# A change to a kernel

A Trainium2 kernel in raw Bass. Each change is traced through the code before it is run; then its result is given, and at the end why.

## The inputs

From the reference program:

~~~python
D_MODEL = 1024
BATCH = 1
SEQ = 2048
DEPTH = 1
SSM_HEADS = 16
SSM_HEAD_DIM = 64
SSM_INNER = SSM_HEADS * SSM_HEAD_DIM
SSM_GROUPS = 4
SSM_HEADS_PER_GROUP = SSM_HEADS // SSM_GROUPS
SSM_STATE = 128
SSM_CONV = 4
SSM_CHUNK = 128
SSM_CONV_DIM = SSM_INNER + 2 * SSM_GROUPS * SSM_STATE
ATTN_HEAD_DIM = 64
ATTN_SLOTS = 8
ATTN_PATTERNS = ((128, 1), (512, 4), (2048, 16))
ATTN_GROUPS = len(ATTN_PATTERNS)
ATTN_Q_WIDTH = ATTN_GROUPS * ATTN_SLOTS * ATTN_HEAD_DIM
ATTN_KV_WIDTH = ATTN_SLOTS * ATTN_HEAD_DIM
ATTN_BLOCK = 128
SC_WIDTH = 512
SC_CONV = 3
N_BRANCH = 3
NORM_EPS = 1e-6
SPLITS = (
    SSM_INNER,
    SSM_CONV_DIM,
    SSM_HEADS,
    ATTN_Q_WIDTH,
    ATTN_KV_WIDTH,
    ATTN_KV_WIDTH,
    ATTN_KV_WIDTH,
    SC_WIDTH,
    SC_WIDTH,
    SC_WIDTH,
    SC_WIDTH,
    N_BRANCH * D_MODEL,
)
IN_WIDTH = sum(SPLITS)
SPLIT_OFFSETS = tuple(int(o) for o in np.cumsum(SPLITS)[:-1])
kernel_name = "hybrid_ssd_dilated_attn_shortconv"
def setup_inputs(seed: int = 0) -> dict:
    key = jax.random.key(seed)
    ks = jax.random.split(key, 16)
    def nrm(k, shape, scale):
        return jax.random.normal(k, shape, jnp.float32) * scale
    x = nrm(ks[0], (BATCH, SEQ, D_MODEL), 1.0)
    norm_pre = 1.0 + nrm(ks[1], (DEPTH, D_MODEL), 0.05)
    norm_post = 1.0 + nrm(ks[2], (DEPTH, D_MODEL), 0.05)
    w_in = nrm(ks[3], (DEPTH, D_MODEL, IN_WIDTH), D_MODEL ** -0.5)
    ssm_conv_w = nrm(ks[4], (DEPTH, SSM_CONV, SSM_CONV_DIM), SSM_CONV ** -0.5)
    ssm_conv_b = nrm(ks[5], (DEPTH, SSM_CONV_DIM), 0.01)
    dt0 = jnp.exp(jax.random.uniform(ks[6], (DEPTH, SSM_HEADS), jnp.float32,
                                     math.log(1e-3), math.log(1e-1)))
    dt_bias = dt0 + jnp.log(-jnp.expm1(-dt0))
    a_log = jnp.log(jax.random.uniform(ks[7], (DEPTH, SSM_HEADS), jnp.float32, 1.0, 16.0))
    d_skip = 1.0 + nrm(ks[8], (DEPTH, SSM_HEADS), 0.05)
    ssm_norm = 1.0 + nrm(ks[9], (DEPTH, SSM_INNER), 0.05)
    sc_conv_w = nrm(ks[10], (DEPTH, SC_CONV, SC_WIDTH), SC_CONV ** -0.5)
    p_ssm = nrm(ks[11], (DEPTH, SSM_INNER, D_MODEL), SSM_INNER ** -0.5)
    p_attn = nrm(ks[12], (DEPTH, ATTN_KV_WIDTH, D_MODEL), ATTN_KV_WIDTH ** -0.5)
    p_sc = nrm(ks[13], (DEPTH, SC_WIDTH, D_MODEL), SC_WIDTH ** -0.5)
    w_out = nrm(ks[14], (DEPTH, D_MODEL, D_MODEL), D_MODEL ** -0.5)
    return {"x": x, "norm_pre": norm_pre, "norm_post": norm_post, "w_in": w_in,
            "ssm_conv_w": ssm_conv_w, "ssm_conv_b": ssm_conv_b, "dt_bias": dt_bias,
            "a_log": a_log, "d_skip": d_skip, "ssm_norm": ssm_norm, "sc_conv_w": sc_conv_w,
            "p_ssm": p_ssm, "p_attn": p_attn, "p_sc": p_sc, "w_out": w_out}
def setup_inputs(seed=0):
    import zlib
    import numpy as np
    out = dict(_drawn_inputs(seed))
    spreads = {}
    factors = {'ssm_conv_b': 6.037, 'd_skip': 9.164}
    for name, (base, spread) in spreads.items():
        noise = np.random.default_rng([zlib.crc32(name.encode()), seed]).standard_normal(out[name].shape)
        drawn = base * np.exp(spread * noise) if base else spread * noise
        out[name] = __import__('jax').numpy.asarray(drawn.astype(out[name].dtype))
    for name, factor in factors.items():
        out[name] = (out[name] * factor).astype(out[name].dtype)
    return out
~~~

## The kernel

This version passes the check below. Parts that the changes do not touch are left out, as marked.

~~~python
import itertools
from contextlib import ExitStack
import concourse.bass as bass
from concourse import mybir
F32 = mybir.dt.float32
F32R = mybir.dt.float32r
ALU = mybir.AluOpType
ACT = mybir.ActivationFunctionType
P = 128
SEQ, DM = 2048, 1024
KC = DM // P
TILES = SEQ // P
BANK = 512
SPANS = SEQ // BANK
HEADS, HDIM, GROUPS, STATE = 16, 64, 4, 128
SSM = HEADS * HDIM
HALF = SEQ // 2
GW = SSM // GROUPS
SLOTS, PATTERNS = 8, ((128, 1), (512, 4), (2048, 16))
KV = SLOTS * HDIM
PAIR = 2 * HDIM
OUT_W = HDIM + 1
SC = 512
# ... lines 24 to 31 left out
C_U = C_G + KV
C_B, C_C, C_GSC = C_U + SC, C_U + 2 * SC, C_U + 3 * SC
C_MERGE = C_U + 4 * SC
IN_W = C_MERGE + 3 * DM
# ... lines 36 to 52 left out
        return [self.sem(f"{name}{i}") for i in range(n)]
def wait_alone(eng, sem, value, carrier):
    eng.wait_ge(sem, value)
# ... lines 56 to 62 stand in the diff
B11, B21, B12, B22 = range(4)
PAD = 4
def columns(u):
    kind, i, _ = SETS[u]
    if kind == "sc":
        f = i // 2 * P
        return (C_B + f, C_GSC + f) if i % 2 else (C_U + f, C_C + f)
    first = {"z": C_Z, "xbc": C_XBC, "q": C_Q, "kv": C_Q + 3 * KV, "g": C_G, "gates": C_MERGE}[kind]
    return first + 2 * P * i, first + 2 * P * i + P
def stage_slots(u):
# ... lines 73 to 75 left out
    if kind == "sc":
# ... lines 77 to 80 left out
def stores_before(u, slot):
    return before(u, lambda x: stage_slots(x).get(slot, 0))
def posted_by_act(u):
    return {"z": 2, "g": 2, "q": 2, "xbc": 2, "sc": SETS[u][1] % 2, "kv": 0, "gates": 0}[SETS[u][0]]
def posted_by_dve(u):
    return {"z": 0, "g": 0, "q": 2, "xbc": 2, "sc": 2, "kv": 0, "gates": 0}[SETS[u][0]]
# ... lines 87 to 92 left out
def padded(kind):
    return kind in ("q", "xbc", "sc")
def projection_stage(nc, w, d, kept, wt, v, v_all, ident, eps, spare):
    BPREP, TSTEP, DT, CHAIN = 1, 9, (41, 44), 46
    with ExitStack() as stack:
        s = Scope(nc, stack)
        cleared, cleared_sems = s.cleared_sem, lambda name, n: [s.cleared_sem(f"{name}{i}") for i in range(n)]
        inner = s.sb("p_ops", [P, 2, 2, 4, BANK], F32R)
        raw_b = s.sb("p_rawb", [P, 2, KC, P])
        sums = s.sb("p_sums", [P, 4, BANK])
        stage = s.sb("p_stage", [P, 4, HALF])
# ... lines 104 to 113 left out
        raw = [wt["raw"][:, 0], wt["raw"][:, 1], raw_b[:, 0], raw_b[:, 1]]
        w_hi, w_lo = wt["w_hi"], wt["w_lo"]
# ... lines 116 to 141 left out
        raw_loaded = cleared_sems("p_raw_loaded", 4)
        sums_made, first_hi, hi_made, w_made, prod = (
# ... lines 144 to 168 left out
        def wait_stage(eng, u, slot):
            n = stores_before(u, slot)
            if n:
                eng.wait_ge(stored[slot], 16 * n)
# ... lines 173 to 182 left out
        with nc.Block() as block:
            @block.sync
            def _(sp):
                def load_raw(u):
                    for m, col in enumerate(columns(u)):
                        slot = u % 2 * 2 + m
                        sp.dma_start(raw[slot], w["w_in"][0, :, col:col + P].rearrange("(c p) n -> p c n", p=P)
                                     ).then_inc(raw_loaded[slot], 16)
                def store_set(u):
                    kind, i, half = SETS[u]
                    tokens = slice(half * HALF, (half + 1) * HALF)
                    if kind == "q":
                        for part in range(2):
                            for m in range(2):
                                tile, slot = 2 * i + m, 2 * part + m
# ... lines 198 to 203 left out
                                for sl in range(2):
                                    to = d["qs"][tile, sl, part * HDIM:(part + 1) * HDIM].rearrange("p (r m) -> p r m", r=r)
                                    sp.dma_start(to[:, :, half * n:(half + 1) * n], stage[sl * HDIM:(sl + 1) * HDIM, slot
                                                                                          ].rearrange("p (r m) -> p r m", r=r)
                                                 ).then_inc(stored[slot], 16)
# ... lines 209 to 212 left out
                    else:
                        for m in range(2):
# ... lines 215 to 218 left out
                            slot = u % 2 * 2 + m
                            sp.dma_start(d[kind][2 * i + m, :, tokens], stage[:, slot]).then_inc(stored[slot], 16)
                def load_x(n):
                    sp.dma_start(x_tile(n), w["x"][0, n * P:(n + 1) * P, :]).then_inc(x_loaded[n], 16)
                def load_first(m):
                    sp.dma_start(raw[m], w["w_in"][0, :, columns(0)[m]:columns(0)[m] + P].rearrange("(c p) n -> p c n", p=P)
                                 ).then_inc(raw_loaded[m], 16)
# ... lines 226 to 235 left out
                for u in range(NSETS):
                    if u + 2 < NSETS:
                        sp.wait_ge(w_made, PRODUCTS * (u + 1))
# ... lines 239 to 244 left out
                    if BPREP - 1 <= u < BPREP + 7:
# ... lines 246 to 248 left out
                        sp.dma_start(work[:, :DM], w["x"][0, (8 + j) * P:(9 + j) * P, :]).then_inc(bx_loaded, 16)
# ... lines 250 to 256 left out
                    if TSTEP - 1 <= u < TSTEP + 4:
# ... lines 258 to 260 left out
                        else:
                            sp.wait_ge(tb_made, 4 * c)
                            sp.dma_start(d["t"][:, :, (c - 1) * BANK:c * BANK].rearrange("b p t -> p b t"),
                                         work[:, :4 * BANK].rearrange("p (b t) -> p b t", b=4)).then_inc(tb_stored, 16)
                        if c < 4:
                            if c:
                                sp.wait_ge(tb_stored, 16 * c)
                            sp.dma_start(work[:, :4 * BANK].rearrange("p (b t) -> p b t", b=4),
                                         d["h"][:, :, c * BANK:(c + 1) * BANK].rearrange("b p t -> p b t")
                                         ).then_inc(tb_loaded, 16)
                    if u == 1:
                        sp.dma_start(dt_raw[:], w["w_in"][0, :, C_DT:C_DT + HEADS].rearrange("(c p) n -> p c n", p=P)
# ... lines 273 to 287 left out
                    if u == TURN - 2:
                        sp.wait_ge(dt_turned, 1)
                        sp.dma_start(work[:, :4 * BANK], d["h"][B11]).then_inc(op_loaded[0], 16)
# ... lines 291 to 299 left out
                    if u == NSETS - 2:
                        last = TURN + sum(n for _, n in SECOND_HALF[:4])
                        for slot in range(4):
                            sp.wait_ge(stored[slot], 16 * stores_before(last, slot))
                        sp.wait_ge(post_made, before(last, posted_by_dve))
                        sp.dma_start(work[:, :SEQ].rearrange("p (b t) -> p b t", t=P), d["xbc"][:, :, :P].rearrange("b p t -> p b t")
# ... lines 306 to 312 stand in the diff
                sp.dma_start(op_flat(1, 1).bitcast(F32), d["h"][B12]).then_inc(b12_loaded, 16)
                store_set(NSETS - 1)
                for slot in range(4):
                    sp.wait_ge(stored[slot], 16 * stores_before(NSETS, slot))
# ... lines 317 to 319 left out
            def _(pool):
# ... lines 321 to 326 left out
                def lo(u, k):
                    pool.wait_ge(hi_made, PRODUCTS * (u - 1) + k + 1)
                    tt(w_lo[:, k], weight(u, k), w_hi[:, k], ALU.subtract).then_inc(w_made, 1)
                def add_sums(u):
                    a11, a12, a21, a22 = (raw[u % 2 * 2 + m][:, 4 * k:4 * k + 4].rearrange("p c n -> p (c n)")
# ... lines 332 to 334 left out
                    tt(sums[:, 1], sums[:, 0], a11, ALU.subtract).then_inc(sums_made, 1)
                    tt(sums[:, 2], a21, a11, ALU.subtract).then_inc(sums_made, 1)
                    pool.wait_ge(sums_made, 4 * u + 2)
                    tt(sums[:, 3], a12, sums[:, 1], ALU.subtract).then_inc(sums_made, 1)
                def first_set():
                    a11, a12, a21, a22 = (raw[m][:, 4 * k:4 * k + 4].rearrange("p c n -> p (c n)")
                                          for m in range(2) for k in range(2))
                    def split(k):
                        pool.tensor_copy(w_hi[:, k], weight(0, k)).then_inc(first_hi, 1)
                        pool.wait_ge(first_hi, k + 1)
                        tt(w_lo[:, k], weight(0, k), w_hi[:, k], ALU.subtract).then_inc(w_made, 1)
                    pool.wait_ge(raw_loaded[0], 16)
                    split(0)
                    pool.wait_ge(raw_loaded[1], 16)
                    tt(sums[:, 0], a21, a22, ALU.add).then_inc(sums_made, 1)
                    pool.wait_ge(sums_made, 1)
                    tt(sums[:, 1], sums[:, 0], a11, ALU.subtract).then_inc(sums_made, 1)
# ... lines 352 to 354 left out
                    tt(sums[:, 2], a21, a11, ALU.subtract).then_inc(sums_made, 1)
# ... lines 356 to 358 left out
                    tt(sums[:, 3], a12, sums[:, 1], ALU.subtract).then_inc(sums_made, 1)
# ... lines 360 to 363 left out
                    tt(op_flat(5, 1), b_raw[B22], op_flat(5, 0), ALU.subtract).then_inc(op_ready[5], 1)
# ... lines 365 to 371 left out
                for u in range(1, NSETS):
                    for m in range(2):
                        pool.wait_ge(raw_loaded[u % 2 * 2 + m], 16 * (u // 2 + 1))
                    if u > 1:
                        pool.wait_ge(hi_made, PRODUCTS * (u - 1))
                    pool.wait_ge(w_made, PRODUCTS * u - 1)
# ... lines 378 to 382 left out
                tt(flat_lo, raw[1].rearrange("p c n -> p (c n)"), flat_hi, ALU.subtract).then_inc(unit_made, 1)
                pool.wait_ge(unit_made, 1)
            @block.tensor
            def _(pe):
# ... lines 387 to 411 left out
                for u in range(NSETS):
                    half = SETS[u][2]
                    for k in range(PRODUCTS):
                        bank = acc[:, bank_of[k]]
                        if u in (0, TURN):
                            pe.wait_ge(op_ready[k], half + 1)
                        if u == 0 and k == 1:
                            pe.wait_ge(ev_act, 12)
                        pe.wait_ge(w_made, PRODUCTS * u + k + 1)
# ... lines 421 to 448 left out
                        if k == 2 and u - 1 in DT:
                            pe.wait_ge(dt_taken, half + 1)
# ... lines 451 to 465 left out
            def _(act):
# ... lines 467 to 478 left out
                def split_op(k, of):
                    act.activation(op_flat(k, 0), of, ACT.Copy).then_inc(op_hi[k], 1)
# ... lines 481 to 497 left out
                for c in range(4):
                    act.wait_ge(t_made, c + 5)
                    act.activation(ops[1][:, 0, c], acc[:, CV + c], ACT.Copy).then_inc(t2_hi, 1)
                split_op(2, b_raw[B11])
                split_op(4, b_raw[B21])
                def product_one(u):
# ... lines 504 to 506 left out
                    act.activation(p1 if u else p1_first, acc[:, X], ACT.Copy).then_inc(p1_made, 1)
                def split_weight(u, k):
# ... lines 509 to 511 left out
                    else:
                        act.wait_ge(raw_loaded[u % 2 * 2 + weight_of[k][1]], 16 * (u // 2 + 1))
                    act.activation(w_hi[:, k], weight(u, k), ACT.Copy).then_inc(hi_made, 1)
                def finish(u, m):
                    kind, i, half = SETS[u]
# ... lines 517 to 520 left out
                    elif kind == "q":
# ... lines 522 to 524 left out
                        act.activation(stage[:, m].bitcast(F32R).rearrange("p (r m) -> p r m", r=r),
                                       body[m].rearrange("p (m r) -> p r m", r=r), ACT.Copy).then_inc(posted, 1)
# ... lines 527 to 537 left out
                for u in range(NSETS):
                    late = u and SETS[u - 1][0] == "xbc"
                    product_one(u)
                    for k in range(PRODUCTS):
# ... lines 542 to 564 left out
                        if k == 0 and u - 1 in DT:
                            half = SETS[u][2]
                            act.wait_ge(dt_prod, half + 1)
# ... lines 568 to 588 left out
                act.activation(op_flat(1, 0), op_flat(1, 1).bitcast(F32), ACT.Copy).then_inc(b12_hi, 1)
                act.wait_ge(unit_loaded, 32)
                act.wait_ge(prod, PRODUCTS * NSETS - 1)
                act.activation(w_hi[:].rearrange("p k n -> p (k n)")[:, 2 * DM:3 * DM], raw[1].rearrange("p c n -> p (c n)"),
                               ACT.Copy).then_inc(unit_hi, 1)
# ... lines 594 to 596 left out
            def _(dve):
# ... lines 598 to 605 left out
                def lo_of(k, of, use):
                    dve.wait_ge(op_hi[k], use)
                    tt(op_flat(k, 1), of, op_flat(k, 0).bitcast(F32), ALU.subtract).then_inc(op_ready[k], 1)
# ... lines 609 to 614 left out
                for c in range(1, KC, 2):
                    ts(stage_flat[:, c * BANK:(c + 1) * BANK], acc[:, c], w_pre[:, c:c + 1], None, ALU.mult).then_inc(ev_dve, 1)
# ... lines 617 to 621 left out
                part = lambda b, c: b_raw[b][:, c * BANK:(c + 1) * BANK]
                for c in range(4):
                    stt(part(B11, c), acc[:, c], w_pre[:, c:c + 1], part(B11, c), ALU.mult, ALU.subtract).then_inc(t_made, 1)
# ... lines 625 to 630 left out
                tt(op_flat(1, 1), t2_raw, op_flat(1, 0).bitcast(F32), ALU.subtract).then_inc(op_ready[1], 1)
                dve.wait_ge(ev_act, 12)
                tt(b_raw[B12], b_raw[B12], b_raw[B22], ALU.subtract).then_inc(t_made, 1)
# ... lines 634 to 637 left out
                tt(b_raw[B21], b_raw[B21], t2_raw, ALU.subtract).then_inc(t_made, 1)
                def convolve(u, m, taps):
                    kind, i, half = SETS[u]
# ... lines 641 to 658 left out
                def finish(u):
                    kind, i, half = SETS[u]
                    done = before(u, posted_by_dve)
                    if kind == "q":
                        for m in range(2):
# ... lines 664 to 666 left out
                            tt(stage[:, 2 + m].bitcast(F32R).rearrange("p (r m) -> p r m", r=r),
                               body[m].rearrange("p (m r) -> p r m", r=r), stage[:, m].rearrange("p (r m) -> p r m", r=r),
                               ALU.subtract).then_inc(post_made, 1)
# ... lines 670 to 697 left out
                for u in range(NSETS):
                    kind, i, half = SETS[u]
# ... lines 700 to 707 left out
                    if TSTEP <= u < TSTEP + 4:
                        c = u - TSTEP
                        part = lambda b: work[:, b * BANK:(b + 1) * BANK]
                        dve.wait_ge(tb_loaded, 16 * (c + 1))
                        tt(part(B11), part(B12), part(B11), ALU.subtract).then_inc(tb_made, 1)
                        tt(part(B12), part(B12), part(B22), ALU.subtract).then_inc(tb_made, 1)
                        dve.wait_ge(tb_made, 4 * c + 2)
                        tt(part(B22), part(B22), part(B11), ALU.subtract).then_inc(tb_made, 1)
                        dve.wait_ge(tb_made, 4 * c + 3)
                        tt(part(B21), part(B21), part(B22), ALU.subtract).then_inc(tb_made, 1)
# ... lines 718 to 771 left out
                    if u - 1 in DT:
                        dve.wait_ge(dt_turned, half + 1)
# ... lines 774 to 780 left out
                        dve.wait_ge(dt_made, 2 * half + 1)
# ... lines 782 to 785 left out
                    if u == CHAIN:
# ... lines 787 to 801 left out
                        stt(v["a"].rearrange("p (c h) -> p c h", h=HEADS), v["dt"].rearrange("p (c h) -> p c h", h=HEADS), -1.0,
                            alog_b[:].unsqueeze(1).to_broadcast([P, TILES, HEADS]), ALU.mult, ALU.mult).then_inc(chain_dve, 1)
# ... lines 804 to 811 left out
                    if kind == "xbc":
                        convolve(u, 0, (3, 2))
                    if u == NSETS - 1:
                        dve.wait_ge(b12_hi, 1)
                        tt(op_flat(1, 1), op_flat(1, 1).bitcast(F32), op_flat(1, 0).bitcast(F32), ALU.subtract
                           ).then_inc(b12_made, 1)
                    if u == CHAIN + 1:
# ... lines 819 to 821 left out
                        tt(t0, ps_last, v["cs"], ALU.subtract).then_inc(chain_dve, 1)
# ... lines 823 to 826 left out
                dve.wait_ge(b12_made, 1)
        s.clear()
def load_keys(sp, d, k_raw, pair, sl, loaded):
# ... lines 830 to 836 stand in the diff
    dt, cs, ecs, elast, wdec, tri, dskip = (v[n] for n in ("dt", "cs", "ecs", "elast", "wdec", "tri", "dskip"))
    with ExitStack() as stack:
        s = Scope(nc, stack)
# ... lines 840 to 846 left out
        xdt = s.sb("s_xdt", [P, SSM + HDIM])
# ... lines 848 to 852 left out
        g_out = raw[:, 1].rearrange("p (a c) n -> p a (c n)", a=2)
# ... lines 854 to 856 left out
        acc = s.ps("s_acc", [P, BANK])
# ... lines 858 to 866 left out
        stored, carried = s.sem("s_stored"), s.sem("s_carried")
        raw_loaded, w_hi_made, g_stored = s.sem("s_raw_loaded"), s.sem("s_whi_r"), s.sems("s_g_stored", 2)
# ... lines 869 to 878 left out
        w_made = s.sem("s_w_made")
        item_made = s.sem("s_item_made")
        item_taken = s.sem("s_item_taken")
        def heads(ap):
            return ap.rearrange("p (h q) -> p h q", q=HDIM)
        def spread(ap, n, width=HDIM):
            return ap.unsqueeze(2).to_broadcast([P, n, width])
        with nc.Block() as block:
            @block.sync
            def _(sp):
                def load_chunk(c, k, first=False):
                    at = bass.ds(c * P, P)
                    if not first:
                        sp.dma_start(xbc_t[:, k], d["xbc"][:, :, at].rearrange("b p t -> p b t")).then_inc(loaded[k], 16)
                    sp.dma_start(z_t[:, k], d["z"][:, :, at].rearrange("b p t -> p b t")).then_inc(z_loaded[k], 16)
                def load_sums(c, k):
                    sp.dma_start(sums[k].rearrange("p h l -> p (h l)"), d["cs"][bass.ds(c, 1)].rearrange(
# ... lines 896 to 909 stand in the diff
                            sp.wait_ge(y_made, 4 * c + 8)
                            sp.dma_start(wt["work"][:, 0], d["kv"][SLOTS // 2]).then_inc(first["v"], 16)
                            sp.wait_ge(z_transposed, c + 1)
                            sp.dma_start(spare[:, :SEQ].bitcast(F32), d["qs"][0, 0]).then_inc(first["q0"], 16)
                        if not (last and k):
                            sp.wait_ge(y_made, 4 * c + 8)
# ... lines 916 to 935 stand in the diff
                with sp.Fori(0, PAIRS - 1) as i:
                    chunks(i, False)
                chunks(PAIRS - 1, True)
                sp.wait_ge(stored, 16 * TILES + 16)
                for j in range(2):
                    sp.wait_ge(g_stored[j], 16 * UNITS + 16)
# ... lines 942 to 949 stand in the diff
                def chunks(i, last):
                    for k in range(2):
                        c = 2 * i + k
                        at = bass.ds(c * HEADS, HEADS)
                        wait_alone(pool, x_tok_ready, c + 1, carried)
                        pool.tensor_tensor(heads(xdt[:, :SSM]), heads(x_tok[:]), spread(dt[:, at], HEADS), ALU.mult
                                           ).then_inc(xdt_ready, 1)
                        wait_alone(pool, state_made, c + 1, carried)
                        pool.tensor_tensor(heads(sdec[:]), heads(state[:]), spread(elast[:, at], HEADS), ALU.mult
                                           ).then_inc(sdec_ready, 1)
                        wait_alone(pool, update_made, c + 1, carried)
                        pool.tensor_tensor(heads(xdec[:]), heads(x_tok[:]), spread(wdec[:, at], HEADS), ALU.mult
                                           ).then_inc(xdec_ready, 1)
# ... lines 963 to 974 stand in the diff
                    chunks(i, False)
                chunks(PAIRS - 1, True)
            @block.tensor
            def _(pe):
                pe.sem_inc(y_made, 8)
                pe.sem_inc(update_made, 1)
                pe.sem_inc(item_made, 4)
                flat_y = ps_y[:].rearrange("p b a q -> p b (a q)")
                with pe.Fori(0, PAIRS) as i:
                    for k in range(2):
# ... lines 985 to 995 stand in the diff
                                pe.matmul(acc[:], w_hi[:, slot, b], hi, start=b == 0, stop=False)
                                pe.matmul(acc[:], w_hi[:, slot, b], lo, start=False, stop=False)
                                last = pe.matmul(acc[:], w_lo[:, slot, b], hi, start=False, stop=b == KC - 1)
                            if part == 1:
                                last.then_inc(item_made, 1)
                        def group(g):
                            pe.wait_ge(mix_made, 4 * c + g + 3)
                            pe.wait_ge(y_taken, 4 * c + g + 1)
                            for j in range(4):
                                at = slice(j * HDIM, (j + 2) * HDIM)
                                pe.matmul(flat_y[:, g % 2, at], mix[:, g % 2, j], xdt[:, g * GW + j * HDIM:
                                          g * GW + (j + 2) * HDIM], start=True, stop=True)
# ... lines 1008 to 1018 left out
                        for g in range(GROUPS):
                            last = pe.matmul(ps_m[:, BANK + g * P:BANK + (g + 1) * P], b_t[:, g], c_t[:, g],
                                             start=True, stop=True)
                        last.then_inc(cb_ready, 1)
                        gates(0)
# ... lines 1024 to 1027 left out
                        last.then_inc(z_transposed, 1)
                        pe.wait_ge(xdt_ready, c + 1)
                        pe.wait_ge(state_made, c + 1)
# ... lines 1031 to 1040 stand in the diff
                        for g in range(GROUPS):
# ... lines 1042 to 1049 stand in the diff
                            last = pe.transpose(ps_m[:, b * P:(b + 1) * P], yn[:, b * P:(b + 1) * P], ident[:])
                        last.then_inc(out_made, 1)
            @block.scalar
            def _(act):
                act.sem_inc(decay_made, 2)
                act.sem_inc(fall_made, 4)
                act.sem_inc(out_taken, 1)
# ... lines 1057 to 1063 stand in the diff
                    if g == 0:
                        act.wait_ge(sums_loaded[k], 16 * use + 16)
                    act.wait_ge(mix_made, 4 * c + g + 1)
                    for j in range(4):
                        last = act.activation(fall[:, g % 2, j], sums[k][:, 4 * g + j], ACT.Relu,
                                              bias=cs[:, bass.ds(c * HEADS + 4 * g + j, 1)], scale=-1.0)
# ... lines 1070 to 1075 left out
                    decay(c, g)
                def chunks(i, last_pair):
                    for k in range(2):
# ... lines 1079 to 1085 stand in the diff
                        act.activation(x_tok[:], ps_x[:], ACT.Copy).then_inc(x_tok_ready, 1)
                        act.wait_ge(b_transposed, c + 1)
                        act.wait_ge(update_made, c + 1)
# ... lines 1089 to 1098 stand in the diff
                            last = act.activation(yn[:, at], yg[:, at], ACT.Square, accum_out=ss[:, g:g + 1])
                        last.then_inc(squared, 1)
                        act.wait_ge(squared, c + 1)
# ... lines 1102 to 1108 stand in the diff
                                       ).then_inc(out_taken, 1)
                falls(0, 0, 0, 0)
                with act.Fori(0, PAIRS - 1) as i:
                    chunks(i, False)
                chunks(PAIRS - 1, True)
            @block.vector
            def _(dve):
# ... lines 1116 to 1124 stand in the diff
                    for k in range(2):
                        c = 2 * i + k
                        dve.wait_ge(cb_ready, c + 1)
                        tt(cbm[:], ps_m[:, BANK:].rearrange("p (g l) -> p g l", l=P),
# ... lines 1129 to 1135 left out
                        def take(g):
                            at = slice(g * GW, (g + 1) * GW)
                            dve.wait_ge(y_made, 4 * c + g + 9)
                            tt(heads(y[:, at]), heads(ps_y[:, g % 2, 1]), spread(ecs[:, bass.ds(c * HEADS + 4 * g, 4)], 4),
# ... lines 1140 to 1166 left out
def load_first_block(sp, w, d, raw, y_lo, loaded):
    for c in range(8):
        sp.dma_start(y_lo[c].bitcast(F32), d["y_ssm"][c, :, :HALF]).then_inc(loaded, 16)
    for p, at, n in (("p_ssm", 0, 8), ("p_sc", 8, 4)):
        sp.dma_start(raw[:, at:at + n], w[p][0, :, :P].rearrange("(c p) n -> p c n", p=P)).then_inc(loaded, 16)
# ... lines 1172 to 1175 left out
def attention_stage(nc, w, d, ident, raw, y_lo, work, spare, first, split, att_all, handed, att_stored):
    NB, PAIRS = TILES, SLOTS // 2
# ... lines 1178 to 1192 left out
    with ExitStack() as stack:
# ... lines 1194 to 1250 left out
        def evacuate_v(eng, parity, copy, which):
# ... lines 1252 to 1255 left out
            copy(v_tok[:, g, quarter * 4:quarter * 4 + 4].rearrange("p b (s q) -> p b s q", q=OUT_W)[:, :, :, :HDIM],
                 ps_t[:, turn_of["v", *which] % 4].rearrange("p b (s q) -> p b s q", q=HDIM)).then_inc(t_taken[parity], 1)
# ... lines 1258 to 1261 left out
        def split_hi(act, unit, sl):
            act.wait_ge(k_loaded, 32 * unit + 32)
            act.wait_ge(s_made, NS + NS // 2 * (unit - 1))
            act.activation(k_hi[:, sl], k_raw, ACT.Copy).then_inc(k_hi_made, 1)
        def split_first_hi(act, n):
            if n == 0:
                act.wait_ge(k_loaded, 32)
            act.activation(k_hi[:, 0, quarter(n)], k_raw[:, quarter(n)], ACT.Copy).then_inc(k_hi_made, 1)
# ... lines 1270 to 1273 left out
        def split_lo(pool, unit, sl):
            pool.wait_ge(k_hi_made, unit + FIRST)
            pool.tensor_tensor(k_lo[:, sl], k_raw, k_hi[:, sl].bitcast(F32), ALU.subtract).then_inc(k_made, 1)
# ... lines 1277 to 1284 left out
        with nc.Block() as block:
            @block.sync
            def _(sp):
# ... lines 1288 to 1308 left out
                for i in range(PAIRS):
                    load_k(i, 1, 2 * i + 1)
                    load_q(i, 1, 2 * i + 1, 0)
                    if i + 1 < PAIRS:
                        sp.wait_ge(v_turned, NV * i + NV)
                        sp.dma_start(v_t, d["kv"][5 + i]).then_inc(v_loaded, 16)
# ... lines 1315 to 1322 left out
                sp.wait_ge(stored[0], 16 * stores[0] * (PAIRS + 1))
            @block.gpsimd
            def _(pool):
# ... lines 1326 to 1346 left out
                pool.wait_ge(handed["w_hi"], 1)
                pool.tensor_tensor(next_w_lo, raw[:, :FIRST_W], next_w_hi.bitcast(F32), ALU.subtract).then_inc(handed["w"], 1)
# ... lines 1349 to 1430 left out
            def _(act):
# ... lines 1432 to 1438 left out
                for j in range(ALL + 2):
# ... lines 1440 to 1452 left out
                    if j == ALL - 20:
                        act.wait_ge(next_loaded, 160)
                        act.wait_ge(s_made, NS + NS // 2 * (2 * PAIRS - 1))
                        copy(next_w_hi, raw[:, :FIRST_W]).then_inc(handed["w_hi"], 1)
                    if j in y_at:
                        c = y_at[j]
                        act.wait_ge(s_made, scored(2 * PAIRS, c * HALF // SEQ))
# ... lines 1460 to 1502 left out
def merge_branches_stage(nc, w, d, ident, raw, y_lo_of_ssd, work, spare, split_keys, att_all, total_odd, handed,
                         att_stored, stored, out_ahead):
    NM, UNITS, LATE, FULL, SECOND, AHEAD, SSM_N = DM // P, 20, 4, 8, 12, 3, 8
    with ExitStack() as stack:
# ... lines 1507 to 1509 left out
        w_hi, w_lo = (x[:].rearrange("p k (c n) -> p k c n", n=P) for x in split_keys)
# ... lines 1511 to 1529 left out
        partial_loaded, raw_loaded = s.sems("b_partial_loaded", 2), s.sems("b_raw_loaded", 2)
        w_hi_made, w_made, y_hi_made, y0_made = (handed[n] for n in ("w_hi", "w", "y_hi", "y0"))
# ... lines 1532 to 1558 left out
        with nc.Block() as block:
            @block.sync
            def _(sp):
                def load_weights(first, u, branches=None):
                    m = u - (0 if first == 0 else LATE if first < SECOND else SECOND)
                    for br, (_, p, at, n) in enumerate(BRANCHES):
                        if branches is not None and br not in branches:
                            continue
                        if chunks_of(first).start <= at < chunks_of(first).stop:
                            sp.wait_ge(w_made, LATE if first == LATE else LATE + 2 + br if branches is not None else u)
# ... lines 1569 to 1658 left out
            def _(pool):
# ... lines 1660 to 1662 left out
                def split(u, k, at):
                    if at.start == 0:
                        first = slice(0, SSM_N)
                        pool.wait_ge(w_first_hi, whole_unit(u) + 1 if isinstance(u, int) else u - 3)
                        tt(w_lo[:, k, first], raw[:, first], w_hi[:, k, first].bitcast(F32), ALU.subtract
                           ).then_inc(w_first_made, 1)
                        at = slice(SSM_N, at.stop)
                    pool.wait_ge(w_hi_made, u + 1)
                    tt(w_lo[:, k, at], raw_of(u if at.start == 12 else 0, at), w_hi[:, k, at].bitcast(F32), ALU.subtract
                       ).then_inc(w_made, 1)
# ... lines 1673 to 1695 left out
            def _(act):
# ... lines 1697 to 1712 left out
                def split(u, k, at, raw_at):
                    if isinstance(u, int) and LATE <= u < FULL:
                        act.wait_ge(late_loaded[u - LATE], 16)
                    else:
                        act.wait_ge(raw_loaded[0], raw_at[0])
                    v = u - 2
                    if not isinstance(u, int) or v >= FULL:
                        act.wait_ge(acc_made[2], v - FULL + 1)
                    elif v >= LATE:
                        act.wait_ge(acc_made[v % 2], v // 2 + 3)
                    elif v >= 0:
                        act.wait_ge(acc_made[1], v + 1)
                    if at.start == 0:
                        first = slice(0, SSM_N)
                        copy(w_hi[:, k, first], raw[:, first]).then_inc(w_first_hi, 1)
                        act.wait_ge(raw_loaded[1], raw_at[1])
                        at = slice(SSM_N, at.stop)
                    copy(w_hi[:, k, at], raw_of(u if at.start == 12 else 0, at)).then_inc(w_hi_made, 1)
                def weights_of_windows(pair):
# ... lines 1732 to 1734 left out
                    for g in (1, 2):
                        for a in range(SLOTS // 2):
                            for h in range(2):
                                part = att[:, 1, g, a, h * OUT_W:h * OUT_W + HDIM]
                                last = act.activation(part, part, ACT.Copy, scale=ex[:, 1, g, 2 * a + h:2 * a + h + 1])
                    last.then_inc(share_made, 1)
                def gates(u, use):
                    for lane, _ in use:
                        n = use_of(lane, u)
                        act.wait_ge(gate_loaded[lane], 16 * n + 16)
                        act.activation(gate[:, lane], gate[:, lane], ACT.Sigmoid).then_inc(gate_made[lane], 1)
# ... lines 1746 to 1916 left out
def output_stage(nc, w, d, out, eps, raw, y_lo, work, spare, split, att_all, total_stored, out_ahead):
    with ExitStack() as stack:
        s = Scope(nc, stack)
        w_hi = [split[c // 4][:].rearrange("p k (c n) -> p (k c) n", n=DM)[:, c % 4] for c in range(KC)]
        w_lo = y_lo
# ... lines 1922 to 1934 left out
        w_hi_made, w_made = s.sem("o_whi_r"), s.sem("o_w_made")
# ... lines 1936 to 2045 left out
def build(nc, w, out):
# ... lines 2047 to 2056 left out
    with ExitStack() as stack:
# ... lines 2058 to 2065 left out
            wt = {"raw": k.sb("raw", [P, 2, KC, P]), "w_hi": k.sb("w_hi", [P, PRODUCTS, BANK], F32R),
                  "w_lo": k.sb("w_lo", [P, PRODUCTS, BANK], F32R), "work": work}
# ... lines 2068 to 2074 left out
        with ExitStack() as inner:
            k = Scope(nc, inner)
            raw = k.sb("b_raw", [P, 16, P])
            y_lo = k.sb("b_ylo_ssd", [P, 8, HALF], F32R)
            y_lo = [y_lo[:, c] for c in range(8)]
            split = [k.sb("key_hi", [P, 2, SEQ], F32R), k.sb("key_lo", [P, 2, SEQ], F32R)]
# ... lines 2081 to 2101 left out
~~~

## The check

Each version is built for the chip and then run in the instruction-level simulator with its race detector on. The run must end, and the outputs must be finite and agree with the reference within bounds. A version can fail by a data race, a semaphore race, a deadlock, NaN or inf, wrong values, a read of memory that it has not written, or a refusal by the build. The simulator fills memory that was never written with NaN and refuses most reads of bytes that still belong to an earlier tile.

## Change 1, to the kernel above

~~~diff
--- before.py
+++ after.py
@@ -56,7 +56,8 @@
     eng.sem_inc(carrier, 1)
 PRODUCTS = SUMS = 7
 FIRST_HALF = (("gates", 12), ("kv", 4), ("g", 2), ("q", 6), ("xbc", 8), ("sc", 8), ("z", 4))
-SECOND_HALF = (("z", 4), ("q", 6), ("xbc", 8), ("sc", 8), ("g", 2), ("kv", 4))
+SECOND_HALF = (("z", 4), ("q", 6), ("xbc", 8), ("sc", 8), ("gates", 4), ("g", 2), ("kv", 4))
+GATES_AHEAD = 2 * dict(SECOND_HALF)["gates"]
 SETS = [(kind, i, half) for half, kinds in enumerate((FIRST_HALF, SECOND_HALF)) for kind, n in kinds for i in range(n)]
 NSETS = len(SETS)
 TURN = sum(n for _, n in FIRST_HALF)
@@ -306,7 +307,7 @@
                                      ).then_inc(chunk_loaded, 16)
                 sp.wait_ge(w_made, PRODUCTS * (NSETS - 1))
                 for slot in range(2):
-                    col = C_MERGE + (1 - slot) * P
+                    col = C_MERGE + (GATES_AHEAD + 1 - slot) * P
                     sp.dma_start(raw[slot], w["w_in"][0, :, col:col + P].rearrange("(c p) n -> p c n", p=P)
                                  ).then_inc(unit_loaded, 16)
                 sp.wait_ge(prod, PRODUCTS * (NSETS - 1) + 2)
@@ -830,7 +831,7 @@
     for half in range(2):
         sp.dma_start(k_raw[HDIM * half:HDIM * (half + 1)], d["kv"][pair, HDIM * sl:HDIM * (sl + 1)]).then_inc(loaded, 16)
 def ssd_gates_stage(nc, w, d, h, wt, v, ident, eps, spare, first):
-    PAIRS, UNITS, ITEMS = TILES // 2, 3 * DM // P, 6
+    PAIRS, UNITS, ITEMS = TILES // 2, 3 * DM // P - GATES_AHEAD, 4
     raw = wt["raw"]
     w_hi, w_lo = (wt[n][:].rearrange("p k n -> p (k n)")[:, :3 * DM].rearrange("p (s c n) -> p s c n", s=3, c=KC)
                   for n in ("w_hi", "w_lo"))
@@ -896,14 +897,15 @@
                         "o h l -> o (h l)").to_broadcast([P, HEADS * P])).then_inc(sums_loaded[k], 16)
                 def load_unit(u):
                     sp.wait_ge(w_made, u)
-                    sp.dma_start(raw[:, 0], w["w_in"][0, :, bass.ds(C_MERGE + P * u, P)].rearrange(
+                    sp.dma_start(raw[:, 0], w["w_in"][0, :, bass.ds(C_MERGE + P * GATES_AHEAD + 2 * (HDIM * u), P)].rearrange(
                         "(c p) n -> p c n", p=P)).then_inc(raw_loaded, 16)
-                def store_item(i, j):
-                    sp.wait_ge(item_taken, ITEMS * i + j + 2)
-                    sp.dma_start(d["gates"][bass.ds(3 * i + j // 2, 1), :, HALF + j % 2 * BANK:HALF + (j % 2 + 1) * BANK
+                def store_item(items, c, j):
+                    sp.wait_ge(item_taken, items + j + 2)
+                    sp.dma_start(d["gates"][bass.ds(GATES_AHEAD + c, 1), :, HALF + j % 2 * BANK:HALF + (j % 2 + 1) * BANK
                                             ].rearrange("o p t -> p (o t)"), g_out[:, j % 2]
                                  ).then_inc(g_stored[j % 2], 16)
                 def chunks(i, last):
+                    items = ITEMS * i
                     for k in range(2):
                         c = 2 * i + k
                         if last and k:
@@ -916,20 +918,19 @@
                             load_chunk(c + 1, 1 - k)
                             sp.wait_ge(fall_made, 4 * c + 4)
                             load_sums(c + 1, 1 - k)
-                            load_unit(3 * i + 2 + k)
-                        store_item(i, 3 * k)
-                        store_item(i, 3 * k + 1)
-                        if k and not last:
-                            load_unit(3 * i + 4)
+                        if not last:
+                            load_unit(c + 2)
+                        store_item(items, c, 2 * k)
                         if last and k:
                             sp.wait_ge(y_made, 4 * c + 12)
                             load_keys(sp, d, wt["work"][:, 1], 0, 0, first["k"])
                             sp.wait_ge(fall_made, 4 * c + 8)
                             sp.dma_start(spare[:, SEQ:].bitcast(F32), d["qs"][4, 0]).then_inc(first["q1"], 16)
-                        store_item(i, 3 * k + 2)
+                        store_item(items, c, 2 * k + 1)
                         sp.wait_ge(out_taken, c + 2)
                         sp.dma_start(d["y_ssm"][:, :, bass.ds(c * P, P)].rearrange("b p t -> p b t"), y_out[:]
                                      ).then_inc(stored, 16)
+                sp.sem_inc(raw_loaded, 16)
                 load_sums(0, 0)
                 load_chunk(0, 0, first=True)
                 sp.dma_start(norm_b[:], w["ssm_norm"][0:1, :].to_broadcast([P, SSM])).then_inc(norm_loaded, 16)
@@ -942,8 +943,8 @@
             @block.gpsimd
             def _(pool):
                 def split(u, slot):
-                    pool.wait_ge(raw_loaded, 16 * u - 16)
-                    wait_alone(pool, item_made, 2 * u, carried)
+                    pool.wait_ge(raw_loaded, 16 * u)
+                    wait_alone(pool, item_made, 2 * u + 2, carried)
                     pool.tensor_copy(w_hi[:, slot], raw[:, 0]).then_inc(w_hi_made, 1)
                     pool.wait_ge(w_hi_made, u)
                     pool.tensor_tensor(w_lo[:, slot], raw[:, 0], w_hi[:, slot], ALU.subtract).then_inc(w_made, 1)
@@ -963,12 +964,10 @@
                         pool.wait_ge(gated, c + 1)
                         pool.tensor_tensor(heads(xd[:]), heads(x_tok[:]), spread(dskip[:], HEADS), ALU.mult
                                            ).then_inc(xd_made, 1)
-                        if k == 0:
-                            split(3 * i + 2, 1)
-                        elif not last:
-                            split(3 * i + 3, 2)
-                            split(3 * i + 4, 0)
+                        if not (last and k):
+                            split(c + 1, 2 * k)
                 pool.sem_inc(xd_made, 1)
+                pool.sem_inc(w_made, 1)
                 pool.memset(xdt[:, SSM:], 0.0)
                 pool.memset(state[:], 0.0).then_inc(state_made, 1)
                 with pool.Fori(0, PAIRS - 1) as i:
@@ -985,11 +984,11 @@
                         c = 2 * i + k
                         b_t, c_t = xbc_t[:, k, 8:12], xbc_t[:, k, 12:16]
                         def gates(half):
-                            j, part = 3 * k + half // 2, half % 2
-                            slot = (j // 2 + 2) % 3
+                            j, part = 2 * k + half // 2, half % 2
+                            slot = 2 - 2 * k
                             if part == 0:
                                 if j % 2 == 0:
-                                    pe.wait_ge(w_made, 3 * i + j // 2 + 1)
+                                    pe.wait_ge(w_made, c + 1)
                                 pe.wait_ge(item_taken, ITEMS * i + j + 1)
                             for b in range(4 * part, 4 * part + 4):
                                 hi, lo = (h[:, 2 * (j % 2) + b // 4, q, b % 4] for q in range(2))
@@ -1031,10 +1030,8 @@
                         group(0)
                         gates(1)
                         group(1)
-                        gates(2)
                         group(2)
                         group(3)
-                        gates(3)
                         pe.wait_ge(b_tok_ready, c + 1)
                         pe.wait_ge(xdec_ready, c + 1)
                         pe.wait_ge(cbm_ready, c + 1)
@@ -1042,8 +1039,8 @@
                             last = pe.matmul(ps_m[:, g * GW:(g + 1) * GW], b_tok[:, g * P:(g + 1) * P],
                                              xdec[:, g * GW:(g + 1) * GW], start=True, stop=True)
                         last.then_inc(update_made, 1)
-                        gates(4)
-                        gates(5)
+                        gates(2)
+                        gates(3)
                         pe.wait_ge(yn_made, c + 1)
                         pe.wait_ge(state_made, c + 2)
                         for b in range(KC):
@@ -1057,7 +1054,6 @@
                 act.sem_inc(stored, 16)
                 act.sem_inc(item_taken, 1)
                 act.sem_inc(loaded[0], 16)
-                act.activation(w_hi[:, 0], raw[:, 0], ACT.Copy).then_inc(w_hi_made, 1)
                 for j in range(2):
                     act.sem_inc(g_stored[j], 16)
                 def falls(c, k, use, g):
@@ -1079,7 +1075,7 @@
                         c = 2 * i + k
                         def take_item(j):
                             act.wait_ge(item_made, ITEMS * i + j + 5)
-                            act.wait_ge(g_stored[j % 2], 48 * i + 16 * (j // 2) + 16)
+                            act.wait_ge(g_stored[j % 2], 32 * i + 16 * (j // 2) + 16)
                             act.activation(g_out[:, j % 2], acc[:], ACT.Copy).then_inc(item_taken, 1)
                         act.wait_ge(x_transposed, c + 1)
                         act.wait_ge(xd_made, c + 1)
@@ -1089,10 +1085,9 @@
                         act.activation(b_tok[:], ps_m[:, :BANK], ACT.Copy).then_inc(b_tok_ready, 1)
                         decay(c, 0)
                         decays(c, k, i, 1)
-                        take_item(3 * k)
                         decays(c, k, i, 2)
                         decays(c, k, i, 3)
-                        take_item(3 * k + 1)
+                        take_item(2 * k)
                         act.wait_ge(gated, c + 2)
                         for g in range(GROUPS):
                             at = slice(g * GW, (g + 1) * GW)
@@ -1102,7 +1097,7 @@
                         act.activation(std[:], ss[:], ACT.Sqrt, bias=eps[:], scale=1.0 / GW).then_inc(std_made, 1)
                         if not (last_pair and k):
                             falls(c + 1, 1 - k, i + k, 0)
-                        take_item(3 * k + 2)
+                        take_item(2 * k + 1)
                         act.wait_ge(out_made, c + 1)
                         act.wait_ge(stored, 16 * c + 16)
                         act.activation(y_out[:], ps_m[:].rearrange("p (b t) -> p b t", t=P), ACT.Copy
@@ -1116,9 +1111,6 @@
                 dve.sem_inc(mix_made, 2)
                 dve.sem_inc(y_taken, 2)
                 dve.sem_inc(gated, 1)
-                dve.sem_inc(w_made, 1)
-                dve.wait_ge(w_hi_made, 1)
-                dve.tensor_tensor(w_lo[:, 0], raw[:, 0], w_hi[:, 0].bitcast(F32), ALU.subtract).then_inc(w_made, 1)
                 dve.wait_ge(norm_loaded, 16)
                 tt, stt = dve.tensor_tensor, dve.scalar_tensor_tensor
                 with dve.Fori(0, PAIRS) as i:
~~~

### Trace

1. The hunks, in order.
   - `SECOND_HALF` gains `("gates", 4)` after `sc`, and `GATES_AHEAD` = 8 is new.
   - The closing loads of the projection into `raw[0]` and `raw[1]` shift by 8 blocks.
   - `UNITS` goes from 24 to 16 and `ITEMS` from 6 to 4.
   - SP: `load_unit` columns, `store_item` indices and waits, placement of the loads, and a new `sem_inc(raw_loaded, 16)`.
   - Pool: the `split` waits, its calls and slots, and a new `sem_inc(w_made, 1)`.
   - PE: the `gates` indices, slot and placement; two calls fewer per chunk.
   - ACT: the starting split is removed, `take_item` is renumbered and one call per chunk goes.
   - DVE: its starting `w_made` increments and low-part split are removed.

2. Set numbering. `FIRST_HALF` sums to 12+4+2+6+8+8+4 = 44, so TURN stays 44. The second half is now z 44–47, q 48–53, xbc 54–61, sc 62–69, gates 70–73, g 74–75, kv 76–79, so NSETS = 80. `DT` = (41, 44) and `CHAIN` = 46 lie before set 70 and keep their neighbours. Does `SECOND_HALF[:4]` still cover xbc? It sums z, q, xbc, sc = 26, giving `last` = 70, as before. At u = 78 SP still waits for the stores of all sets below 70. Closed.

3. New gates sets. `columns` gives C_MERGE + 256·i and the next 128 for i = 0..3, so blocks 0–7. `store_set` falls to `d[kind][2 * i + m, :, tokens]` with half 1, so `d["gates"][0..7]` receives tokens 1024–2047. Stage slots are `u % 2 * 2 + m`, and reuse is counted by `stores_before`, which sums over SETS. `posted_by_act` and `posted_by_dve` are both 0 for gates, as for kv. The evacuation lines are left out; the printed counts are generic in u. The new neighbours are sc→gates and gates→g, and no printed special case names either.

4. Tail loads. SP waits `w_made` ≥ 7·79, so set 78 is split. Set 78 is even and used raw slots 0 and 1; set 79 uses 2 and 3. NSETS moved by an even number, so the overwrite is safe. The columns are slot 0 → block 9 and slot 1 → block 8. ACT waits `unit_loaded` ≥ 32 and copies `raw[1]` to flat columns 2048–3071 of `w_hi`, which is slot 2. Pool's `flat_lo` is made from `raw[1]` too; its definition is left out, and PE formerly read unit 0 from slot 2 in `w_lo`. Block 8 is therefore in slot 2, and block 9 sits raw in `raw[:, 0]`.

5. Which slot does each chunk read? PE uses `slot = 2 - 2 * k`, so even chunks read slot 2 and odd chunks slot 0. Pool's `split(c + 1, 2 * k)` writes unit 1 to slot 0 at c = 0, unit 2 to slot 2 at c = 1, and unit 15 to slot 0 at c = 14. Unit c is always in the slot chunk c reads. Slot 1 is unused.

6. `w_made` and `w_hi_made`. Pool's `sem_inc` makes `w_made` 1, covering unit 0, whose bytes came from the projection. Split u brings it to u+1. PE waits c+1 for unit c: 1 at c = 0, 8 at c = 7, 16 at c = 15. Only Pool increments it now. With ACT's copy removed, split(1) takes `w_hi_made` to 1 and waits 1; split(15) waits 15. The removed DVE pair of increments was the old units 0 and 1; both are replaced.

7. `raw_loaded` and the raw buffer. SP's increment gives 16, and split(1) waits 16. Are the block 9 bytes present? ACT waited both unit loads inside the previous Block. `load_unit(2)` waits `w_made` ≥ 2, after split(1) has finished reading, then brings 32, which split(2) waits for. So at most one load is in flight and no wait can be met by another increment. SP calls `load_unit(c + 2)` for c = 0..13, units 2–15. Split(15) at c = 14 waits 240 = 16 + 14·16. Column at u = 15: C_MERGE + 1024 + 1920, ending at C_MERGE + 3072, inside the width.

8. Could a split overwrite weights still being read? `item_made` starts at 4 and gains 2 per chunk. Split u overwrites unit u−2, whose two items end at 4 + 2(u−1) = 2u + 2, exactly the new wait. For u = 1 it is 4, met by PE's initial increment, and slot 0 has no earlier reader in this stage. For u = 15 it is 32 = 4 + 28, after chunk 13.

9. Accumulator. `gates(0)` and `gates(1)` make item 2k, and `gates(2)` and `gates(3)` make 2k+1, each with b 0..7, start at b = 0 and stop at b = 7. PE waits `item_taken` ≥ 4i + j + 1 from an initial 1, so the previous item has been copied out before the bank is restarted. ACT waits `item_made` ≥ 4i + j + 5. At i = 7, j = 3 that is 36 = 4 + 32. This keeps PE and ACT off the bank together, which the Trainium skill's PSUM page says the hardware does not arbitrate. `j % 2` equals half // 2, so `h` selects the right token bank.

10. Output buffer. `take_item` waits `g_stored` ≥ 32i + 16(j//2) + 16; at i = 7, j = 2 it is 256, meaning fifteen earlier stores plus the initial 16. `store_item` waits 4i + j + 2, the exact take. Destinations are blocks 8 + c for c = 0..15, so 8–23, which complete the 24 with step 3. The final wait, 16·16 + 16, matches the sixteen stores per parity.

11. Can the moved calls deadlock? PE finishes `gates(1)` after `group(0)` and needs no item take until `gates(2)`, after the update matmuls. ACT runs decays 2 and 3 before `take_item(2k)`; these need DVE mixes, and PE's groups 1–3 wait only on mixes and y takes. So ACT reaches the take and `gates(2)` proceeds. ACT's `take_item(2k + 1)` precedes its `out_made` wait, and PE's `gates(3)` precedes its `yn_made` wait. SP's `load_unit(c + 2)` waits on split(c+1), which needs items through chunk c−1 and `gated` ≥ c+1, also from chunk c−1 given the initial 1. No cycle appears.

12. Last chunk, c = 15. The loads of `work[:, 1]` and `spare[:, SEQ:]` now follow the first of two stores instead of the second of three. Do they lose an ordering? They keep explicit waits `y_made` ≥ 72 and `fall_made` ≥ 68, covering every group and fall of chunk 15. Pool skips split there, and PE at c = 15 needs `w_made` 16, reached by split(15).

13. Legality. Pool's copy and subtract use the forms already in `split`, all in SBUF. No buffer grows.

14. Weighing: no fault was found. The riskiest new access is Pool's first split of `raw[:, 0]`, ordered by ACT's `act.wait_ge(unit_loaded, 32)` before the stage and by `load_unit`'s `w_made` wait afterwards. The residue is the unprinted evacuation code for gates between sc and g. The forecast is that it passes.

Verdict before the run: it passes the check (chance of passing: 85 in 100).

### Result

The version passed the check. It also gave the right result on a Trainium2 chip.

## Why change 1 passed

A near version failed with a semaphore race:

~~~text
SemaphoreRace: Pool (I-15556) increments semaphore 144:s_w_made from 1 to 2 and is not ordered after PE (I-25210)'s wait for it >= 1, which can be met by DVE (I-16444) (incremented it to 1) and also by this update: on hardware the wait may pass after either.
~~~

From that version to this one:

~~~diff
--- before.py
+++ after.py
@@ -898,12 +898,13 @@
                 def load_unit(u):
                     sp.wait_ge(w_made, u)
-                    sp.dma_start(raw[:, 0], w["w_in"][0, :, bass.ds(C_MERGE + P * GATES_AHEAD + P * u, P)].rearrange(
+                    sp.dma_start(raw[:, 0], w["w_in"][0, :, bass.ds(C_MERGE + P * GATES_AHEAD + 2 * (HDIM * u), P)].rearrange(
                         "(c p) n -> p c n", p=P)).then_inc(raw_loaded, 16)
-                def store_item(i, j):
-                    sp.wait_ge(item_taken, ITEMS * i + j + 2)
-                    sp.dma_start(d["gates"][bass.ds(GATES_AHEAD + 2 * i + j // 2, 1), :, HALF + j % 2 * BANK:HALF + (j % 2 + 1) * BANK
+                def store_item(items, c, j):
+                    sp.wait_ge(item_taken, items + j + 2)
+                    sp.dma_start(d["gates"][bass.ds(GATES_AHEAD + c, 1), :, HALF + j % 2 * BANK:HALF + (j % 2 + 1) * BANK
                                             ].rearrange("o p t -> p (o t)"), g_out[:, j % 2]
                                  ).then_inc(g_stored[j % 2], 16)
                 def chunks(i, last):
+                    items = ITEMS * i
                     for k in range(2):
                         c = 2 * i + k
@@ -920,5 +921,5 @@
                         if not last:
                             load_unit(c + 2)
-                        store_item(i, 2 * k)
+                        store_item(items, c, 2 * k)
                         if last and k:
                             sp.wait_ge(y_made, 4 * c + 12)
@@ -926,5 +927,5 @@
                             sp.wait_ge(fall_made, 4 * c + 8)
                             sp.dma_start(spare[:, SEQ:].bitcast(F32), d["qs"][4, 0]).then_inc(first["q1"], 16)
-                        store_item(i, 2 * k + 1)
+                        store_item(items, c, 2 * k + 1)
                         sp.wait_ge(out_taken, c + 2)
                         sp.dma_start(d["y_ssm"][:, :, bass.ds(c * P, P)].rearrange("b p t -> p b t"), y_out[:]
@@ -967,4 +968,5 @@
                             split(c + 1, 2 * k)
                 pool.sem_inc(xd_made, 1)
+                pool.sem_inc(w_made, 1)
                 pool.memset(xdt[:, SSM:], 0.0)
                 pool.memset(state[:], 0.0).then_inc(state_made, 1)
@@ -1110,5 +1112,4 @@
                 dve.sem_inc(y_taken, 2)
                 dve.sem_inc(gated, 1)
-                dve.sem_inc(w_made, 1)
                 dve.wait_ge(norm_loaded, 16)
                 tt, stt = dve.tensor_tensor, dve.scalar_tensor_tensor
~~~

The easiest place to break is the first increments of `w_made`, which now counts units 0 and 1 differently. PE's first wait is `pe.wait_ge(w_made, c + 1)`, that is 1 at c = 0. Pool's `split(1, 0)` takes the count from 1 to 2. It needs only `raw_loaded` 16, met by `sp.sem_inc(raw_loaded, 16)`, `item_made` 4, met by `pe.sem_inc(item_made, 4)`, and chunk 0's earlier Pool waits, none of which the printed lines tie to PE's wait or to DVE's increment.

The near version made the first increment with `dve.sem_inc(w_made, 1)`. Pool's could then also meet PE's wait, which the message states: Pool's 1 to 2 is not ordered after a wait that DVE meets; PE's I-25210 is likely the c = 0 wait.

The line that holds is `pool.sem_inc(w_made, 1)` with the DVE line removed: both increments come from Pool in queue order, so 1 means unit 0 only. The rule, from the message, is that a wait must not be meetable by either of two engines' unordered increments.

In the old kernel DVE made the first two increments, and `load_unit(2)` waited for `w_made` 2 before Pool's first split could pass its `raw_loaded` wait of 16.

The trace in hindsight. The forecast was right. Step 6 decided it: "Only Pool increments it now". It counted 1 at c = 0 and 16 at c = 15 correctly, but did not say that the single incrementer is what removes the race, and step 14 ranked the raw buffer as the riskiest place instead. The recounts hold: 80 sets, `w_made` ≥ 553, split(15)'s `raw_loaded` 240 and `item_made` 32, `g_stored` 256, `y_made` 72, `fall_made` 68. Steps 3 and 4 rested on left-out evacuation code and the definition of `flat_lo`; the pass, in the simulator and on the chip, settles both doubts for this run.

To carry over. When a change moves a counter's starting increment while another engine starts counting one step earlier, check which engine makes each of the first increments and whether a wait could be met by either. Increments kept on one engine's queue close that case here.
